# A change to a kernel

A Trainium2 kernel in Tile. Each change is traced through the code before it is run; then its result is given, and at the end why.

## The inputs

From the reference program:

~~~python
D_MODEL = 1024
BATCH = 1
SEQ = 512
DEPTH = 2
D_MIX = D_MODEL
RWKV_WIDTH = D_MIX // 4
RWKV_HEAD_DIM = 64
RWKV_HEADS = RWKV_WIDTH // RWKV_HEAD_DIM
RWKV_DECAY_RANK = 64
RWKV_A_RANK = 64
RWKV_V_RANK = 32
RWKV_GATE_RANK = 128
RWKV_GN_EPS = 64e-5
S5_WIDTH = D_MIX // 4
S5_GROUP_DIM = 16
S5_GROUPS = S5_WIDTH // S5_GROUP_DIM
S5_STATE = 64
S5_DT_MIN = 0.001
S5_DT_MAX = 0.1
GDN_WIDTH = D_MIX - RWKV_WIDTH - S5_WIDTH
GDN_HEAD_DIM = 128
GDN_HEADS = GDN_WIDTH // GDN_HEAD_DIM
GDN_CONV = 4
GDN_CHUNK = 64
D_FF = 2816
RMS_EPS = 1e-6
L2_EPS = 1e-12
RWKV_SPLITS = (RWKV_WIDTH, RWKV_WIDTH, RWKV_WIDTH, RWKV_DECAY_RANK, RWKV_A_RANK, RWKV_GATE_RANK)
RWKV_COLS = 3 * RWKV_WIDTH + RWKV_DECAY_RANK + RWKV_A_RANK + RWKV_GATE_RANK
S5_COLS = S5_WIDTH
GDN_COLS = 4 * GDN_WIDTH + 2 * GDN_HEADS
P_MAIN = RWKV_COLS + S5_COLS + GDN_COLS
kernel_name = 'hybrid_rwkv7_s5_gdn_macaron_sandwich'
_first_inputs = setup_inputs
_narrow_inputs = setup_inputs
~~~

The reference program's inputs, by name, type and shape:

~~~text
x: float32 [1, 512, 1024]
norm_gain: float32 [2, 6, 1024]
ffn_w1: float32 [2, 2, 1024, 2816]
ffn_w3: float32 [2, 2, 1024, 2816]
ffn_w2: float32 [2, 2, 2816, 1024]
w_in: float32 [2, 1024, 3336]
w_in_vres: float32 [1, 1024, 32]
w_out: float32 [2, 1024, 1024]
rwkv_mu: float32 [2, 1024]
rwkv_w0: float32 [2, 256]
rwkv_w_w2: float32 [2, 64, 256]
rwkv_a0: float32 [2, 256]
rwkv_w_a2: float32 [2, 64, 256]
rwkv_w_g2: float32 [2, 128, 256]
rwkv_k_k: float32 [2, 256]
rwkv_k_a: float32 [2, 256]
rwkv_r_k: float32 [2, 4, 64]
rwkv_ln_w: float32 [2, 256]
rwkv_ln_b: float32 [2, 256]
rwkv_v0: float32 [1, 256]
rwkv_w_v2: float32 [1, 32, 256]
s5_a_re: float32 [2, 16, 64]
s5_a_im: float32 [2, 16, 64]
s5_log_dt: float32 [2, 16]
s5_b_re: float32 [2, 16, 64, 16]
s5_b_im: float32 [2, 16, 64, 16]
s5_c_re: float32 [2, 16, 16, 64]
s5_c_im: float32 [2, 16, 16, 64]
s5_d: float32 [2, 256]
s5_w_glu: float32 [2, 256, 256]
s5_b_glu: float32 [2, 256]
gdn_conv_w: float32 [2, 4, 1536]
gdn_a_log: float32 [2, 4]
gdn_dt_bias: float32 [2, 4]
gdn_norm_w: float32 [2, 128]
~~~

## The kernel

This version passes the check below. Parts that the changes do not touch are left out, as marked.

~~~python
import math
from contextlib import ExitStack
import numpy as np
import concourse.bass as bass
import concourse.tile as tile
from concourse import bacc, mybir
from concourse._compat import with_exitstack
from concourse.bass_utils import run_bass_kernel_spmd
from concourse.masks import make_identity
F32 = mybir.dt.float32
F32R = mybir.dt.float32r
BF16 = mybir.dt.bfloat16
I32 = mybir.dt.int32
AF = mybir.ActivationFunctionType
ALU = mybir.AluOpType
AX = mybir.AxisListType
P = 128
D = 1024
SEQ = 512
HALF = 256
DFF = 2816
NF = DFF // P
KT = D // P
DEPTH = 2
EPS = 1e-6
GN_EPS = 64e-5
L2_EPS = 1e-12
C0 = 0.5 * math.exp(-0.5)
NEG = -30000.0
# ... lines 30 to 34 left out
class Trunk:
    def __init__(self, ctx, tc, io, opts):
        self.tc, self.nc, self.io, self.o = tc, tc.nc, io, opts
        mk = lambda name, bufs, **kw: ctx.enter_context(tc.tile_pool(name=name, bufs=bufs, **kw))
        self.cst = mk("cst", 1)
        self.lay = mk("lay", 1)
        self.res = mk("res", 1)
        self.wts = mk("wts", 3)
        self.ht = mk("ht", 18)
        self.fw = mk("fw", 2)
        self.inp = mk("inp", 1)
        self.mw = mk("mw", 1)
        self.tiny = mk("tiny", 2)
        self.dr = mk("dr", 1, space=bass.MemoryType.DRAM)
        self.ps = mk("ps", 1, space=bass.MemoryType.PSUM)
        self.uid = 0
        self.split_n = 0
        self.state = {}
    def n(self, s):
        self.uid += 1
        return f"{s}_{self.uid}"
    def b4(self, shape, name, dt=F32):
        return self.mw.tile(shape, dt, tag="b4", name=self.n(name), bufs=self.o.get("b4", 8))
    def b2(self, shape, name, dt=F32):
        return self.mw.tile(shape, dt, tag="b2", name=self.n(name), bufs=self.o.get("b2", 11))
    def b1(self, shape, name, dt=F32):
        return self.mw.tile(shape, dt, tag="b1", name=self.n(name), bufs=self.o.get("b1", 7))
    def sm(self, shape, name, dt=F32, bufs=None):
        return self.tiny.tile(shape, dt, tag=name, name=self.n(name), bufs=bufs or 2)
    def mx(self, shape, name):
        return self.ps.tile(shape, F32, tag="mx", name=self.n(name), bufs=3)
    def acc(self, shape, name):
        return self.ps.tile(shape, F32, tag="acc", name=self.n(name), bufs=4)
    def hb(self, shape, name):
        return self.ps.tile(shape, F32, tag="hb", name=self.n(name), bufs=1)
    def band(self, n, width, step, off, name):
        nc = self.nc
        t = self.cst.tile([P, n], F32, name=name, tag=name)
        nc.gpsimd.affine_select(out=t, in_=self.ones[:, :n], pattern=[[-step, n]], compare_op=ALU.is_ge, fill=0.0,
                                base=-off, channel_multiplier=1)
        nc.gpsimd.affine_select(out=t, in_=t, pattern=[[step, n]], compare_op=ALU.is_ge, fill=0.0,
                                base=off + width - 1, channel_multiplier=-1)
        return t
    def constants(self):
        nc, c = self.nc, self.cst
        self.ident = c.tile([P, P], F32, name="ident", tag="ident")
        make_identity(nc, self.ident)
        self.ones = c.tile([P, P], F32, name="ones", tag="ones")
        nc.gpsimd.memset(self.ones, 1.0)
        self.mhalf = c.tile([P, 4], F32, name="mhalf", tag="mhalf")
        nc.gpsimd.memset(self.mhalf, -0.5)
        self.maskK = c.tile([P, 2, P], F32, name="maskK", tag="maskK")
        self.maskB = c.tile([P, 2, P], F32, name="maskB", tag="maskB")
        for t, b, sgn in ((self.maskK[:, 0], -1, 1), (self.maskK[:, 1], 0, 1), (self.maskB[:, 0], -1, 1)):
            nc.gpsimd.affine_select(out=t, in_=self.ones, pattern=[[1, P]], compare_op=ALU.is_ge, fill=0.0, base=b,
                                    channel_multiplier=-1)
        nc.gpsimd.tensor_scalar(self.maskB[:, 1], self.maskK[:, 1], -1.0, 0.0, ALU.mult, ALU.add)
        self.triu = self.maskK[:, 1]
        self.identb = c.tile([P, P], BF16, name="identb", tag="identb")
        nc.vector.tensor_copy(self.identb, self.ident)
        self.negm = c.tile([P, P], BF16, name="negm", tag="negm")
# ... lines 96 to 100 left out
        self.id16 = c.tile([64, 16, 16], F32, name="id16", tag="id16")
        nc.gpsimd.memset(self.id16, 0.0)
        nc.gpsimd.memset(self.id16.rearrange("p a b -> p (a b)")[:, 0:256:17], 1.0)
    def params(self, l):
        nc, io = self.nc, self.io
        L = {}
        rows = self.lay.tile([P, P], F32, tag="rows", name=self.n("rows"), bufs=1)
        nc.gpsimd.memset(rows, 0.0)
        def put(r, ap, n):
            nc.sync.dma_start(out=rows[r:r + n], in_=ap)
# ... lines 111 to 125 left out
        lt = self.lay.tile([P, 2], F32, tag="lt", name=self.n("lt"), bufs=1)
        nc.sync.dma_start(out=lt[R_LDT:R_LDT + 8], in_=io["s5_log_dt"][l].rearrange("(p t) -> p t", t=2))
        nc.vector.tensor_copy(rows[R_LDT:R_LDT + 8].rearrange("p (t n) -> p t n", t=2),
                              lt[R_LDT:R_LDT + 8].unsqueeze(2).to_broadcast([8, 2, 64]))
        pt = self.mx([P, P], "prmt")
        nc.tensor.transpose(pt, rows, self.ident)
        pr = self.lay.tile([P, P], F32, tag="pr", name=self.n("pr"), bufs=2)
        nc.vector.tensor_copy(pr, pt)
        hf = self.lay.tile([P, 24], F32, tag="hf", name=self.n("hf"), bufs=2)
        nc.vector.tensor_scalar(hf[:, 0:22], pr[:, 0:22], 0.5, None, ALU.mult)
        omm = self.lay.tile([P, 10], F32, tag="omm", name=self.n("omm"), bufs=2)
        nc.vector.tensor_scalar(omm[:, 0:8], pr[:, 0:8], -1.0, 1.0, ALU.mult, ALU.add)
        nc.vector.tensor_scalar(omm[:, 8:10], pr[:, R_KA:R_KA + 2], -0.5, 1.0, ALU.mult, ALU.add)
        L.update(pr=pr, hf=hf, omm=omm)
        def t(tag, shape, src, bufs=1):
            tl = self.lay.tile(shape, F32, tag=tag, name=self.n(tag), bufs=bufs)
            nc.sync.dma_start(out=tl, in_=src)
            return tl
        wa = self.lay.tile([P, 256], F32, tag="wa", name=self.n("wa"), bufs=1)
        nc.sync.dma_start(out=wa[0:64], in_=io["rwkv_w_w2"][l])
# ... lines 146 to 160 left out
        L["dtb"] = t("dtb", [P, 4], io["gdn_dt_bias"][l].partition_broadcast(P))
        m = 40 if l > 0 else 8
        wt = self.lay.tile([P, 8, 40], F32, tag="wt", name=self.n("wt"), bufs=1)
        if l > 0:
            nc.sync.dma_start(out=wt[:, :, 0:32], in_=io["w_in_vres"][l - 1].rearrange("(k p) c -> p k c", p=P))
        nc.sync.dma_start(out=wt[:, :, m - 8:m], in_=io["w_in"][l][:, 3328:3336].rearrange("(k p) c -> p k c", p=P))
        th = self.lay.tile([P, 8, 40], F32R, tag="th", name=self.n("th"), bufs=1)
        tl = self.lay.tile([P, 8, 40], F32R, tag="tl", name=self.n("tl"), bufs=1)
        nc.scalar.activation(th[:, :, :m], wt[:, :, :m], AF.Copy)
        nc.vector.tensor_tensor(tl[:, :, :m], wt[:, :, :m], th[:, :, :m].bitcast(F32), ALU.subtract)
        L.update(th=th, tl=tl, m=m)
        self.L = L
        return L
    def weight(self, src, shape):
        nc = self.nc
        raw = self.wts.tile([P] + shape, F32, tag="raw", name=self.n("raw"))
        nc.sync.dma_start(out=raw, in_=src)
        hi = self.wts.tile([P] + shape, F32R, tag="whi", name=self.n("whi"))
        lo = self.wts.tile([P] + shape, F32R, tag="wlo", name=self.n("wlo"))
        nc.scalar.activation(hi, raw, AF.Copy)
        self.split_n += 1
        k = self.o.get("pool_every", 4)
        eng = nc.gpsimd if k and self.split_n % k == 0 else nc.vector
        eng.tensor_tensor(lo, raw, hi.bitcast(F32), ALU.subtract)
        return hi, lo
    def mm3(self, out, lh, ll, rh, rl, start, stop):
        mm = self.nc.tensor.matmul
        mm(out, lh, rh, start=start, stop=False)
        mm(out, lh, rl, start=False, stop=False)
        mm(out, ll, rh, start=False, stop=stop)
    def rstd(self, ss, n, scale, eps, name):
        nc = self.nc
        t = self.sm([P, n], name + "v")
        nc.gpsimd.tensor_scalar(t, ss, scale, eps, ALU.mult, ALU.add)
        r = self.sm([P, n], name + "r")
        nc.gpsimd.tensor_tensor(r, t, self.mhalf[:, :n], ALU.pow)
        return r
    def prenorm(self, h, grow):
        nc, pr = self.nc, self.L["pr"]
        xs = []
        for i in range(2):
            x = self.x[2 * h + i]
            s = self.b4([P, D], "xs")
            ss = self.sm([P, 1], "ss")
            nc.scalar.activation(s, x, AF.Square, accum_out=ss)
            r = self.rstd(ss, 1, 1.0 / D, EPS, "pn")
            nc.vector.tensor_scalar(s, x, r, None, ALU.mult)
            xs.append(s)
        hi, lo = [], []
        for k2 in range(KT // 2):
            pt = self.acc([P, 2, HALF], "xt")
            for kk in range(2):
                k = 2 * k2 + kk
                for i in range(2):
                    nc.tensor.transpose(pt[:, kk, i * P:(i + 1) * P], xs[i][:, k * P:(k + 1) * P], self.ident)
            for kk in range(2):
                k = 2 * k2 + kk
                a = self.ht.tile([P, HALF], F32R, tag="ht", name=self.n("hth"))
                b = self.ht.tile([P, HALF], F32R, tag="ht", name=self.n("htl"))
                nc.scalar.activation(a, pt[:, kk], AF.Copy, scale=pr[:, grow + k:grow + k + 1])
                nc.vector.scalar_tensor_tensor(b, pt[:, kk], pr[:, grow + k:grow + k + 1], a.bitcast(F32), ALU.mult,
                                               ALU.subtract)
                hi.append(a)
                lo.append(b)
        return hi, lo
    def postnorm(self, accs, h, gain, half):
        nc = self.nc
        for i in range(2):
            x = self.x[2 * h + i]
            ss = self.sm([P, 2], "pss")
            for d in range(2):
                junk = self.fw.tile([P, 512], BF16, tag="junk", name=self.n("junk"), bufs=1)
                nc.scalar.activation(junk, accs[i][d], AF.Square, accum_out=ss[:, d:d + 1])
            s1 = self.sm([P, 1], "ps1")
            nc.gpsimd.tensor_tensor(s1, ss[:, 0:1], ss[:, 1:2], ALU.add)
            f = 4.0 if half else 1.0
            r = self.rstd(s1, 1, f / D, f * EPS, "po")
            for d in range(2):
                t = self.b2([P, 512], "pt")
                nc.vector.scalar_tensor_tensor(t, accs[i][d], r, gain[:, d * 512:(d + 1) * 512], ALU.mult, ALU.mult)
                nc.vector.tensor_tensor(x[:, d * 512:(d + 1) * 512], x[:, d * 512:(d + 1) * 512], t, ALU.add)
    def gain(self, l, i):
        t = self.b4([P, D], "gain")
        self.nc.sync.dma_start(out=t, in_=self.io["norm_gain"][l, i].partition_broadcast(P))
        return t
    def ffn(self, l, b, h):
        nc, io = self.nc, self.io
        hi, lo = self.prenorm(h, R_G0 if b == 0 else R_G4)
        w1, w3, w2 = io["ffn_w1"][l, b], io["ffn_w3"][l, b], io["ffn_w2"][l, b]
        accs = None
        def up(f):
            pb = self.hb([P, 2, HALF], "ph")
            for j, w in enumerate((w1, w3)):
                wh, wl = self.weight(w[:, f * P:(f + 1) * P].rearrange("(k p) f -> p k f", p=P), [KT, P])
                for k in range(KT):
                    self.mm3(pb[:, j], wh[:, k], wl[:, k], hi[k], lo[k], k == 0, k == KT - 1)
            t = self.fw.tile([P, HALF], F32, tag="gt", name=self.n("gt"))
            nc.scalar.activation(t, pb[:, 0], AF.Tanh, scale=0.5)
            u = self.fw.tile([P, HALF], F32, tag="gu", name=self.n("gu"))
            nc.vector.scalar_tensor_tensor(u, t, 1.0, pb[:, 0], ALU.add, ALU.mult)
            nc.vector.tensor_tensor(u, u, pb[:, 1], ALU.mult)
            gh = self.fw.tile([P, HALF], F32R, tag="gh", name=self.n("gh"))
            gl = self.fw.tile([P, HALF], F32R, tag="gl", name=self.n("gl"))
            nc.scalar.activation(gh, u, AF.Copy, scale=0.5)
            nc.vector.scalar_tensor_tensor(gl, u, 0.5, gh.bitcast(F32), ALU.mult, ALU.subtract)
            return gh, gl
        def down(f, g):
            wh, wl = self.weight(w2[f * P:(f + 1) * P, :], [D])
            for i in range(2):
                for d in range(2):
                    self.mm3(accs[i][d], g[0][:, i * P:(i + 1) * P], g[1][:, i * P:(i + 1) * P],
                             wh[:, d * 512:(d + 1) * 512], wl[:, d * 512:(d + 1) * 512], f == 0, f == NF - 1)
        g = up(0)
        for f in range(1, NF + 1):
            g2 = up(f) if f < NF else None
            if accs is None:
                accs = [[self.acc([P, 512], "acc") for d in range(2)] for i in range(2)]
            down(f - 1, g)
            g = g2
        self.postnorm(accs, h, self.gain(l, 1 if b == 0 else 5), True)
    def proj(self, l, h):
        nc, io, L = self.nc, self.io, self.L
# ... lines 283 to 285 left out
        I = {}
        m = L["m"]
        pt = self.acc([P, HALF], "pt")
        for k in range(KT):
            self.mm3(pt[:m], L["th"][:, k, :m], L["tl"][:, k, :m], hi[k], lo[k], k == 0, k == KT - 1)
        I["ba"] = self.inp.tile([40, HALF], F32, tag="ba", name=self.n("ba"))
        nc.scalar.activation(I["ba"][:m], pt[:m], AF.Copy)
        def pair(c):
            pb = self.acc([P, 2, HALF], "pp")
            for j in range(2):
                c0 = (c + j) * P
                wh, wl = self.weight(w[:, c0:c0 + P].rearrange("(k p) f -> p k f", p=P), [KT, P])
                for k in range(KT):
                    self.mm3(pb[:, j], wh[:, k], wl[:, k], hi[k], lo[k], k == 0, k == KT - 1)
            return pb
        inp = lambda tag, shape: self.inp.tile(shape, F32, tag=tag, name=self.n(tag))
        I["rk"] = inp("rk", [P, 4, HALF])
        I["v"] = inp("v", [P, 2, HALF])
        I["wag"] = inp("wag", [P, 2, HALF])
        if h == 0:
            self.cr = self.lay.tile([P, 8], F32, tag="cr", name=self.n("cr"), bufs=2)
            self.cg = self.lay.tile([P, 12, 3], F32, tag="cg", name=self.n("cg"), bufs=2)
        for c in range(0, 8, 2):
            pb = pair(c)
            ext = self.b2([P, 2, HALF + 1], "ext")
            if h == 0:
                nc.gpsimd.memset(ext[:, :, 0:1], 0.0)
            else:
                nc.gpsimd.tensor_scalar(ext[:, :, 0:1], self.cr[:, c:c + 2].unsqueeze(2), 1.0, 0.0, ALU.mult, ALU.add)
            nc.scalar.activation(ext[:, :, 1:], pb, AF.Copy)
# ... lines 316 to 318 left out
            for j in range(2):
                i = c + j
                dst = I["rk"][:, i] if i < 4 else I["v"][:, i - 4] if i < 6 else I["wag"][:, i - 6]
                t = self.b1([P, HALF], "c1")
                nc.scalar.activation(t, pb[:, j], AF.Copy, scale=omm[:, i:i + 1])
                nc.vector.scalar_tensor_tensor(dst, ext[:, j, 0:HALF], pr[:, R_MU + i:R_MU + i + 1], t, ALU.mult, ALU.add)
        pb = pair(8)
# ... lines 326 to 330 left out
        I.update(qk=qk, v2=v2)
        for c in (4, 6, 0, 2, 8, 10):
            pb = pair(10 + c)
            ext = self.b2([P, 2, HALF + 3], "exg")
            if h == 0:
                nc.gpsimd.memset(ext[:, :, 0:3], 0.0)
            else:
                nc.gpsimd.tensor_scalar(ext[:, :, 0:3], self.cg[:, c:c + 2], 1.0, 0.0, ALU.mult, ALU.add)
            nc.scalar.activation(ext[:, :, 3:], pb, AF.Copy)
            if h == 0:
                nc.gpsimd.tensor_scalar(self.cg[:, c:c + 2], ext[:, :, HALF:HALF + 3], 1.0, 0.0, ALU.mult, ALU.add)
            for j in range(2):
                i = c + j
                cw = lambda q: pr[:, R_CONV + 12 * q + i:R_CONV + 12 * q + i + 1]
                a = self.b1([P, HALF], "cv")
                nc.scalar.activation(a, pb[:, j], AF.Copy, scale=cw(3))
                for q in range(3):
                    nc.vector.scalar_tensor_tensor(a, ext[:, j, q:q + HALF], cw(q), a, ALU.mult, ALU.add)
                t = self.b1([P, HALF], "ct")
                nc.scalar.activation(t, a, AF.Tanh, scale=0.5)
                dst = qk[:, i, 1] if i < 4 else qk[:, i - 4, 0] if i < 8 else v2[:, i - 8]
                nc.vector.scalar_tensor_tensor(dst, t, 1.0, a, ALU.add, ALU.mult)
        gw = inp("gw", [P, 2, 512])
        I["gw"] = gw
        pg = [self.acc([P, 512], "pg") for _ in range(2)]
        for kq in range(4):
            wh, wl = self.weight(w[256 * kq:256 * kq + 256, 2816:3328].rearrange("(k p) f -> p k f", p=P), [2, 512])
            for kk in range(2):
                k = 2 * kq + kk
                for i in range(2):
                    s = slice(i * P, (i + 1) * P)
                    self.mm3(pg[i], hi[k][:, s], lo[k][:, s], wh[:, kk], wl[:, kk], k == 0, k == KT - 1)
        for i in range(2):
            t = self.b2([P, 512], "tg")
            nc.scalar.activation(t, pg[i], AF.Tanh, scale=0.5)
            nc.vector.scalar_tensor_tensor(t, t, 1.0, pg[i], ALU.add, ALU.mult)
            nc.gpsimd.tensor_tensor(gw[:, i].rearrange("p (h c) -> p h c", h=4), t.rearrange("p (h c) -> p h c", h=4),
                                    L["nw"].unsqueeze(1).to_broadcast([P, 4, P]), ALU.mult)
        return I
    def inverse(self, AT, name):
        nc = self.nc
        NH = 8
        scr = self.dr.tile([P, NH, P], F32, tag=name + "scr", name=self.n("scr"), bufs=1)
        nc.sync.dma_start(out=scr, in_=AT)
        blk = self.b1([64, 16, 16], "blk")
        sv = scr.rearrange("(b j) h (e i) -> b h j e i", j=16, i=16)
        for b in range(8):
            nc.sync.dma_start(out=blk[b * NH:(b + 1) * NH], in_=sv[b, :, :, b, :])
        X0 = self.b1([64, 16, 16], "X0")
        tmp = self.b1([64, 16, 16], "tmp")
        nc.vector.tensor_copy(X0, self.id16)
        for j in range(15):
# ... lines 383 to 387 left out
        XT = self.b1([64, 16, 16], "XT")
        nc.vector.tensor_copy(XT, X0.rearrange("p a b -> p b a"))
        res = []
        for nm, src in (("X", X0), ("W", XT)):
            s2 = self.dr.tile([8, NH, 16, 16], F32, tag=name + "s" + nm, name=self.n("s2"), bufs=1)
            nc.sync.dma_start(out=s2.rearrange("b h i k -> (b h) i k"), in_=src)
            xc = self.b1([P, NH, 16], "xc")
            for b in range(8):
                nc.sync.dma_start(out=xc[16 * b:16 * b + 16], in_=s2[b].rearrange("h i k -> i h k"))
            xb = self.b4([P, NH, 8, 16], "xb" + nm)
            nc.gpsimd.tensor_tensor(xb, xc.unsqueeze(2).to_broadcast([P, NH, 8, 16]),
                                    self.bd16.unsqueeze(1).unsqueeze(3).to_broadcast([P, NH, 8, 16]), ALU.mult)
            res.append(xb.rearrange("p h b k -> p h (b k)"))
        X, W = res
        for bs, mask in ((16, self.m16), (32, self.m32)):
            q = 64 // bs
            for g in range(2):
# ... lines 405 to 409 left out
                Y = self.b1([P, 4, q, bs], "Y")
# ... lines 411 to 415 left out
                nc.vector.tensor_tensor(xe, xe, pz.rearrange("p h q k -> p (h q) k"), ALU.subtract)
                pt = self.mx([P, 4, P], "ptx")
                for h in hs:
                    nc.tensor.transpose(pt[:, h - 4 * g], X[:, h], self.ident)
                nc.scalar.activation(W[:, 4 * g:4 * g + 4], pt, AF.Copy)
        for g in range(2):
# ... lines 422 to 424 left out
            Y = self.b1([P, 4, 64], "Y2")
# ... lines 426 to 431 left out
    def rwkv(self, l, h, I, mixT):
        nc, L = self.nc, self.L
# ... lines 434 to 459 left out
        gref = self.sm([P, 2, 2], "gref")
        nc.scalar.activation(gref, cum[:, :, :, 64], AF.Exp, scale=-C0)
        ref = self.sm([P, 2, 2], "ref")
        nc.vector.tensor_copy(ref, cum[:, :, :, 64])
        nc.vector.tensor_tensor(cum, cum, ref.unsqueeze(3).to_broadcast([P, 2, 2, P + 1]), ALU.subtract)
        Gp = self.b2([P, 2, 2, P + 1], "Gp")
        nc.scalar.activation(Gp, cum, AF.Exp, scale=-C0)
        Gn = self.b2([P, 2, 2, P], "Gn")
        nc.scalar.activation(Gn, cum[:, :, :, 1:], AF.Exp, scale=C0)
        gend = self.sm([P, 2, 2], "gend")
        nc.vector.tensor_copy(gend, Gp[:, :, :, P])
# ... lines 471 to 474 left out
        nc.scalar.activation(sq, kr, AF.Square)
        ar = self.b4([P, 2, 2, 2, P], "ar")
        be = self.b2([P, 2, 2, P], "be")
        ka = self.b2([P, 2, 2, P], "ka")
# ... lines 479 to 503 left out
        if l == 0:
            nc.sync.dma_start(out=self.vf[h], in_=v)
        else:
            vf = self.b2([P, 2, HALF], "vf")
            nc.sync.dma_start(out=vf, in_=self.vf[h])
# ... lines 509 to 512 left out
            for j in range(2):
                nc.scalar.activation(tv[:, j], pv[:, j], AF.Tanh, bias=hf[:, R_V0 + j:R_V0 + j + 1], scale=0.5)
            nc.gpsimd.tensor_tensor(vf, vf, v, ALU.subtract)
            f2 = lambda t: t.rearrange("p j t -> p (j t)")
# ... lines 517 to 522 left out
        for src, dst, sc in ((be, bn, -1.0), (ka, kn, 1.0), (vv, vn, 1.0)):
            pt = self.mx([P, 2, 2, P], "ptn")
            for c in range(2):
                for j in range(2):
                    nc.tensor.transpose(pt[:, c, j], src[:, j, c], self.ident)
            nc.scalar.activation(dst.rearrange("p c (j k) -> p c j k", j=2), pt, AF.Copy, scale=sc)
        AT = self.b4([P, 8, P], "AT")
        AB = self.b4([P, 8, P], "AB")
        RV = self.b2([P, 2, 256], "RV")
        YV = self.b2([P, 2, 256], "YV")
        for c in range(2):
            AK = self.b4([P, 2, 2, 2, P], "AK")
            for o in range(2):
                q = slice(64 * o, 64 * o + 64)
                pk = self.mx([P, 2, 2, P], "pk")
                for j in range(2):
# ... lines 539 to 556 left out
        W = self.inverse(AT, "r")
        for c in range(2):
            first = h == 0 and c == 0
            if not first:
                S0 = self.b1([P, 2, P], "S0")
                for j in range(2):
                    nc.vector.tensor_scalar(S0[:, j], self.Sr[:, j], gref[:, j, c:c + 1], None, ALU.mult)
# ... lines 564 to 566 left out
                R = self.b1([P, 256], "R")
                nc.vector.tensor_tensor(R, p1, RV[:, c], ALU.add)
            else:
                R = RV[:, c]
# ... lines 571 to 573 left out
            SA = self.b1([P, 256], "SA")
# ... lines 575 to 577 left out
            for j in range(2):
                s = slice(j * P, (j + 1) * P)
                nc.tensor.matmul(p3[:, j], kn[:, c, s], vn[:, c, s], start=True, stop=False)
                nc.tensor.matmul(p3[:, j], bn[:, c, s], SA[:, s], start=False, stop=True)
            Sn = self.lay.tile([P, 2, P], F32, tag="Sr", name=self.n("Sr"), bufs=2)
            if first:
                t = p3
            else:
                t = self.b1([P, 2, P], "St")
                nc.vector.tensor_tensor(t, p3, S0, ALU.add)
            bdm = self.hmask
# ... lines 589 to 592 left out
            for j in range(2):
                if not first:
                    nc.tensor.matmul(p4[:, j * P:(j + 1) * P], ar[:, j, c, 1], S0[:, j], start=True, stop=False)
                for o in range(2):
                    hd = 2 * j + o
                    nc.tensor.matmul(p4[:, 64 * hd:64 * hd + 64], AB[:, 4 * c + hd], SA[:, 64 * hd:64 * hd + 64],
                                     start=first, stop=first or o == 1)
            y = self.b1([P, 4, 64], "y")
            nc.vector.tensor_tensor(y, p4.rearrange("p (h k) -> p h k", h=4), YV[:, c].rearrange("p (h k) -> p h k", h=4), ALU.add)
            bc = lambda t: t.unsqueeze(2).to_broadcast([P, 4, 64])
# ... lines 603 to 605 left out
            nc.vector.tensor_tensor(y, y, bc(s1), ALU.add)
            ysq = self.b1([P, 4, 64], "ysq")
            nc.scalar.activation(ysq, y, AF.Square)
            s2 = self.sm([P, 4], "gs2")
            nc.vector.tensor_reduce(s2, ysq, axis=AX.X, op=ALU.add)
            r = self.rstd(s2, 4, 1.0 / 64, GN_EPS, "gn")
            nc.vector.tensor_tensor(y, y, bc(r), ALU.mult)
            yf = y.rearrange("p h k -> p (h k)")
            nc.gpsimd.tensor_tensor(yf, yf, L["lnw"], ALU.mult)
            nc.gpsimd.tensor_tensor(yf, yf, L["lnb"], ALU.add)
            bo = self.b1([P, 4, 64], "bo")
            nc.gpsimd.tensor_tensor(bo, vn[:, c].rearrange("p (h k) -> p h k", h=4), bc(sb[:, c]), ALU.mult)
            nc.gpsimd.tensor_tensor(yf, yf, bo.rearrange("p h k -> p (h k)"), ALU.add)
            pg = self.mx([P, 256], "pg")
            nc.tensor.matmul(pg, sg[:, c * P:(c + 1) * P], L["wg2"], start=True, stop=True)
            nc.vector.tensor_tensor(yf, yf, pg, ALU.mult)
            pt = self.mx([P, 2, P], "pty")
            for j in range(2):
                nc.tensor.transpose(pt[:, j], yf[:, j * P:(j + 1) * P], self.ident)
            nc.scalar.activation(mixT[:, 0:2, c * P:(c + 1) * P], pt, AF.Copy)
    def newton(self, x, shape, name):
        nc = self.nc
        t = self.sm(shape, name + "t", I32)
        nc.vector.tensor_scalar(t, x.bitcast(I32), 1, None, ALU.logical_shift_right)
        y = self.sm(shape, name + "y")
        nc.vector.tensor_scalar(y.bitcast(I32), t, -1.0, float(0x5F3759DF), ALU.mult, ALU.add)
        a = self.sm(shape, name + "a")
        for _ in range(4):
            nc.vector.scalar_tensor_tensor(a, y, -0.5, x, ALU.mult, ALU.mult)
            nc.vector.tensor_tensor(a, a, y, ALU.mult)
            nc.vector.scalar_tensor_tensor(y, a, 1.5, y, ALU.add, ALU.mult)
        return y
    def gdn(self, l, h, I, mixT):
        nc, L = self.nc, self.L
        qk, v2, gw = I["qk"], I["v2"], I["gw"]
        bo = L["m"] - 8
        pt = self.mx([P, 2, 8], "pba")
        for c in range(2):
            nc.tensor.transpose(pt[:, c], I["ba"][bo:bo + 8, c * P:(c + 1) * P], self.ident[bo:bo + 8, bo:bo + 8])
        sm = lambda name: self.sm([P, 2, 4], name)
        beta = sm("beta")
        nc.scalar.activation(beta, pt[:, :, 0:4], AF.Tanh, scale=0.5)
        nc.vector.tensor_scalar(beta, beta, 0.5, 0.5, ALU.mult, ALU.add)
        bcl = lambda t: t.unsqueeze(1).to_broadcast([P, 2, 4])
        xa = sm("xa")
        nc.vector.tensor_tensor(xa, pt[:, :, 4:8], bcl(L["dtb"]), ALU.add)
        ab = sm("ab")
        nc.vector.scalar_tensor_tensor(ab, xa, -1.0, xa, ALU.mult, ALU.max)
        e = sm("ge")
        nc.scalar.activation(e, ab, AF.Exp, scale=-1.0)
        d = sm("gd")
        nc.vector.tensor_scalar(d, e, 2.0, None, ALU.add)
# ... lines 658 to 694 left out
        nc.vector.tensor_scalar(m, pn.rearrange("p a b c -> p (a b c)"), 4.0 * L2_EPS * L2_EPS, None, ALU.max)
        rs = self.newton(m, [P, 16], "nw")
        rk, rq = rs[:, 0:8], rs[:, 8:16]
        sk = self.sm([P, 8], "sk")
# ... lines 699 to 707 left out
        AT = self.b4([P, 8, P], "ATg")
        AQ = self.b4([P, 8, P], "AQg")
        kd = self.b4([P, 8, P], "kd")
        vs = self.b4([P, 8, P], "vs")
        for c in range(2):
            tk = slice(c * P, (c + 1) * P)
            h4 = slice(4 * c, 4 * c + 4)
            pd = self.mx([P, 4, P], "pd")
            for hd in range(4):
                nc.tensor.matmul(pd[:, hd], gf[:, 4 * c + hd:4 * c + hd + 1].to_broadcast([P, P]), self.triu, start=True, stop=False)
                nc.tensor.matmul(pd[:, hd], self.identb, self.negm, start=False, stop=True)
            DT = self.b2([P, 4, P], "DT")
# ... lines 720 to 731 left out
            for src, dst, sc in ((lambda hd: qk[:, hd, 0, tk], kd, kds), (lambda hd: v2[:, hd, tk], vs, sk)):
                pt = self.mx([P, 4, P], "ptg")
                for hd in range(4):
                    nc.tensor.transpose(pt[:, hd], src(hd), self.ident)
                nc.vector.tensor_tensor(dst[:, h4], pt, bch(sc[:, h4]), ALU.mult)
        W = self.inverse(AT, "g")
        for c in range(2):
            first = h == 0 and c == 0
            tk = slice(c * P, (c + 1) * P)
            h4 = slice(4 * c, 4 * c + 4)
            if not first:
                S = self.Sg
# ... lines 744 to 746 left out
                R = self.b2([P, 4, P], "Rg")
# ... lines 748 to 752 left out
            else:
                R = vs[:, h4]
# ... lines 755 to 762 left out
            Sn = self.lay.tile([P, 4, P], F32, tag="Sg", name=self.n("Sg"), bufs=2)
            if first:
                nc.scalar.activation(Sn, p5, AF.Copy)
            else:
                nc.vector.tensor_tensor(Sn, p5, Sd, ALU.add)
            o = self.b2([P, 4, P], "og")
            if not first:
                p3 = self.mx([P, 4, P], "g3")
                for hd in range(4):
# ... lines 772 to 776 left out
            if first:
                nc.scalar.activation(o, p4, AF.Copy)
            else:
                nc.vector.tensor_tensor(o, p4, o, ALU.add)
            self.Sg = Sn
            osq = self.b2([P, 4, P], "osq")
            ss = self.sm([P, 4], "oss")
            for hd in range(4):
                nc.scalar.activation(osq[:, hd], o[:, hd], AF.Square, accum_out=ss[:, hd:hd + 1])
            nc.gpsimd.tensor_tensor(ss, ss, rq2[:, h4], ALU.mult)
            r = self.rstd(ss, 4, 1.0 / P, EPS, "on")
            nc.gpsimd.tensor_tensor(r, r, rqs[:, h4], ALU.mult)
            for hd in range(4):
                nc.vector.scalar_tensor_tensor(o[:, hd], o[:, hd], r[:, hd:hd + 1], gw[:, c, hd * P:(hd + 1) * P], ALU.mult, ALU.mult)
            pt = self.mx([P, 4, P], "pto")
            for hd in range(4):
                nc.tensor.transpose(pt[:, hd], o[:, hd], self.ident)
            nc.scalar.activation(mixT[:, 4:8, tk], pt, AF.Copy)
    def cmul(self, outr, outi, ar, ai, br, bi, shape):
        nc = self.nc
        t1 = self.b1(shape, "cm1")
        t2 = self.b1(shape, "cm2")
        nc.vector.tensor_tensor(outr, ar, br, ALU.mult)
        nc.vector.tensor_tensor(t1, ai, bi, ALU.mult)
        nc.vector.tensor_tensor(outi, ar, bi, ALU.mult)
        nc.vector.tensor_tensor(t2, ai, br, ALU.mult)
        nc.vector.tensor_tensor(outr, outr, t1, ALU.subtract)
        nc.vector.tensor_tensor(outi, outi, t2, ALU.add)
    def exp_acc(self, x, name):
        nc = self.nc
        t = lambda s: self.sm([P, 8], name + s, bufs=1)
        M = 12582912.0
# ... lines 809 to 822 left out
    def sincos(self, x, name):
        nc = self.nc
        t = lambda s: self.sm([P, 8], name + s, bufs=1)
        M = 12582912.0
# ... lines 827 to 848 left out
    def s5_setup(self, l):
        nc, io, L = self.nc, self.io, self.L
        pr = L["pr"]
        t8 = lambda s: self.sm([P, 8], "s5" + s, bufs=1)
        TT = lambda o, a, b, op: nc.vector.tensor_tensor(o, a, b, op)
# ... lines 854 to 884 left out
        T = self.b2([P, 8, NC5], "cosT")
        U = self.b2([P, 8, NC5], "sinT")
# ... lines 887 to 901 left out
        self.m4 = self.lay.tile([P, 8], F32, tag="m4", name=self.n("m4"), bufs=2)
# ... lines 903 to 943 left out
        Q = [[self.b4([P, 4, 5, 32], "Q") for _ in range(2)] for _ in range(2)]
# ... lines 945 to 947 left out
        for j in range(5):
            for z in range(2):
                for g in range(2):
                    q = slice(64 * g, 64 * g + 64)
                    for hp in range(2):
                        nc.gpsimd.tensor_scalar(Q[z][hp][q, :, j, 16 * g:16 * g + 16], cur[z][q, 4 * hp:4 * hp + 4],
                                                1.0 - 2 * z, 0.0, ALU.mult, ALU.add)
            if j < 4:
                nx = (self.b1([P, 8, 16], "Qcr"), self.b1([P, 8, 16], "Qci"))
                self.cmul(nx[0], nx[1], b16(abr), b16(abi), cur[0], cur[1], [P, 8, 16])
                cur = nx
# ... lines 959 to 961 left out
        for hp in range(2):
# ... lines 963 to 970 left out
            K = self.b2([P, 4, P], "K5")
            nc.gpsimd.tensor_tensor(K, self.ident.unsqueeze(1).to_broadcast([P, 4, P]),
                                    pr[:, R_D + 4 * hp:R_D + 4 * hp + 4].unsqueeze(2).to_broadcast([P, 4, P]), ALU.mult)
            for s in range(4):
                q = slice(32 * s, 32 * s + 32)
                nc.vector.tensor_tensor(K[q, :, 32 * s:], K[q, :, 32 * s:], pk[q, :, 0:P - 32 * s], ALU.add)
            nc.sync.dma_start(out=W5[:, 4 * hp:4 * hp + 4, 4], in_=K)
    def s5(self, l, h, I, mixT):
        nc, L = self.nc, self.L
# ... lines 980 to 982 left out
        scr = self.dr.tile([4, 32, 8, NC5], F32, tag="s5u", name=self.n("s5u"), bufs=1)
# ... lines 984 to 988 left out
        T = self.b2([P, 8, NC5], "T5")
        U = self.b2([P, 8, NC5], "U5")
        M = self.b2([P, 8, NC5], "M5")
# ... lines 992 to 1002 left out
        V = nc.vector.tensor_tensor
        G = nc.gpsimd.tensor_tensor
# ... lines 1005 to 1010 left out
        X = [self.b2([P, 8, NC5 + 1], "X5r"), self.b2([P, 8, NC5 + 1], "X5i")]
        if h == 0:
            for z in range(2):
                nc.gpsimd.memset(X[z][:, :, 0:1], 0.0)
        else:
            for z, Z in enumerate((Zr, Zi)):
                nc.vector.tensor_copy(X[z][:, :, 0], self.xc[z])
# ... lines 1018 to 1030 left out
        if h == 0:
            self.xc = [self.lay.tile([P, 8], F32, tag=f"xc{z}", name=self.n("xc"), bufs=1) for z in range(2)]
            for z in range(2):
                nc.vector.tensor_copy(self.xc[z], X[z][:, :, NC5])
        py = self.mx([P, 8, NC5], "y5")
        for p2 in range(4):
            lx = self.b4([P, 2, 3, P], "lx5")
            nc.sync.dma_start(out=lx, in_=W5[:, 2 * p2:2 * p2 + 2, 2:5])
            for p in range(2):
# ... lines 1040 to 1046 left out
        V(s2, s1, py, ALU.mult)
        nc.scalar.activation(s2, s2, AF.Tanh, scale=math.sqrt(2.0 / math.pi))
        nc.vector.scalar_tensor_tensor(f(s1), f(s2), 1.0, f(py), ALU.add, ALU.mult)
        scz = self.dr.tile([4, 8, 32, NC5], F32, tag="s5z", name=self.n("s5z"), bufs=1)
# ... lines 1051 to 1061 left out
        for j in range(2):
            nc.scalar.activation(tg[:, j].rearrange("p t c -> p (t c)"), pz[:, j], AF.Tanh, bias=hf[:, R_BG + j:R_BG + j + 1],
                                 scale=0.25)
        g1 = lambda t: t.rearrange("p j t c -> p (j t c)")
        nc.vector.scalar_tensor_tensor(g1(tg), g1(tg), 1.0, g1(z2), ALU.add, ALU.mult)
        nc.scalar.activation(mixT[:, 2:4].rearrange("p j (c t) -> p j t c", t=CH5), tg, AF.Copy, scale=0.25)
    def mix(self, l, h, I):
        mixT = self.inp.tile([P, KT, HALF], F32, tag="mixT", name=self.n("mixT"))
        self.rwkv(l, h, I, mixT)
        self.gdn(l, h, I, mixT)
        self.s5(l, h, I, mixT)
        if self.o.get("debug"):
            self.nc.sync.dma_start(out=self.io[f"mix{l}"][h], in_=mixT)
        return mixT
    def outp(self, l, h, mixT):
        nc, io = self.nc, self.io
        accs = [[self.acc([P, 512], "acc") for d in range(2)] for i in range(2)]
        for k in range(KT):
            a = self.ht.tile([P, HALF], F32R, tag="ht", name=self.n("mh"))
            b = self.ht.tile([P, HALF], F32R, tag="ht", name=self.n("ml"))
            nc.scalar.activation(a, mixT[:, k], AF.Copy)
            nc.vector.tensor_tensor(b, mixT[:, k], a.bitcast(F32), ALU.subtract)
            wh, wl = self.weight(io["w_out"][l][k * P:(k + 1) * P, :], [D])
            for i in range(2):
                s = slice(i * P, (i + 1) * P)
                for d in range(2):
                    e = slice(d * 512, (d + 1) * 512)
                    self.mm3(accs[i][d], a[:, s], b[:, s], wh[:, e], wl[:, e], k == 0, k == KT - 1)
        self.postnorm(accs, h, self.gain(l, 3), False)
    def run(self):
        nc, io, o = self.nc, self.io, self.o
        self.x = []
        for t in range(4):
            xt = self.res.tile([P, D], F32, tag=f"x{t}", name=f"x{t}")
            nc.sync.dma_start(out=xt, in_=io["x"][0, t * P:(t + 1) * P, :])
            self.x.append(xt)
        self.constants()
        self.hmask = self.cst.tile([P, P], F32, name="hmask", tag="hmask")
        nc.vector.tensor_copy(self.hmask.rearrange("p (h k) -> p h k", h=2), self.hind.unsqueeze(2).to_broadcast([P, 2, 64]))
        self.vf = [self.dr.tile([P, 2, HALF], F32, name=f"vf{h}", tag=f"vf{h}") for h in range(2)]
        self.s5w = [self.dr.tile([P, 8, 5, P], F32, name=f"s5w{l}", tag=f"s5w{l}") for l in range(DEPTH)]
        s5t = [[self.dr.tile([P, 512], F32, name=f"s5t{l}{i}", tag=f"s5t{l}{i}") for i in range(3)] for l in range(DEPTH)]
        self.s5t = {(l, i): s5t[l][i] for l in range(DEPTH) for i in range(3)}
        ff = o.get("ffn", True)
        depth = o.get("depth", DEPTH)
        def A(l, h):
            if ff:
                self.ffn(l, 0, h)
        def B(l, h):
            if ff:
                self.ffn(l, 1, h)
        Ls = {0: self.params(0)}
        A(0, 0)
        I0 = self.proj(0, 0)
        self.s5_setup(0)
        for l in range(depth):
            m0 = self.mix(l, 0, I0)
            A(l, 1)
            I1 = self.proj(l, 1)
            m1 = self.mix(l, 1, I1)
            self.outp(l, 0, m0)
            B(l, 0)
            if l + 1 < depth:
                Lc = self.L
                Ls[l + 1] = self.params(l + 1)
                A(l + 1, 0)
                I0 = self.proj(l + 1, 0)
                self.s5_setup(l + 1)
                Ln, self.L = self.L, Lc
            self.outp(l, 1, m1)
            B(l, 1)
            if l + 1 < depth:
                self.L = Ln
        for t in range(4):
            nc.sync.dma_start(out=io["out"][0, t * P:(t + 1) * P, :], in_=self.x[t])
@with_exitstack
def tile_trunk(ctx: ExitStack, tc: tile.TileContext, io, opts):
    Trunk(ctx, tc, io, opts).run()
NAMES = (
    "x", "norm_gain", "ffn_w1", "ffn_w3", "ffn_w2", "w_in", "w_in_vres", "w_out", "rwkv_mu", "rwkv_w0", "rwkv_w_w2", "rwkv_a0",
    "rwkv_w_a2", "rwkv_w_g2", "rwkv_k_k", "rwkv_k_a", "rwkv_r_k", "rwkv_ln_w", "rwkv_ln_b", "rwkv_v0", "rwkv_w_v2", "s5_a_re",
    "s5_a_im", "s5_log_dt", "s5_b_re", "s5_b_im", "s5_c_re", "s5_c_im", "s5_d", "s5_w_glu", "s5_b_glu", "gdn_conv_w", "gdn_a_log",
    "gdn_dt_bias", "gdn_norm_w",
)
def kernel(**inputs):
    arrays = {n: np.ascontiguousarray(np.asarray(inputs[n])) for n in NAMES}
    nc = bacc.Bacc("TRN2", target_bir_lowering=False, num_devices=1)
    io = {n: nc.dram_tensor(f"in_{n}", a.shape, mybir.dt.from_np(a.dtype), kind="ExternalInput").ap() for n, a in arrays.items()}
    io["out"] = nc.dram_tensor("out_0_dram", arrays["x"].shape, mybir.dt.from_np(arrays["x"].dtype), kind="ExternalOutput").ap()
    with tile.TileContext(nc) as tc:
        tile_trunk(tc, io, {})
    r = run_bass_kernel_spmd(nc, [{f"in_{n}": a for n, a in arrays.items()}], core_ids=[0])
    return r.results[0]["out_0_dram"]
~~~

## The check

Each version is built for the chip and then run in the instruction-level simulator with its race detector on. The run must end, and the outputs must be finite and agree with the reference within bounds. A version can fail by a data race, a semaphore race, a deadlock, NaN or inf, wrong values, a read of memory that it has not written, or a refusal by the build. The simulator fills memory that was never written with NaN and refuses most reads of bytes that still belong to an earlier tile. Tile gives a tile its slot at its first write; tiles of one tag take their slots in the order in which the code first writes them, while other ready work may be reordered; a deadlock over slots is found when the kernel is built. The race detector takes semaphore waits and drains, with what follows from them, as order. Queue order serves between TensorE's matmuls and transposes, except in the row-tile case below; on another engine it does not order a compute instruction's write after an earlier compute instruction's read, whatever the distance. It also counts as data races, when nothing orders them, two engines on one PSUM bank and 32-partition quadrant, reads included; two matmuls from different row tiles of one tiling mode into one bank and quadrant; and two Pool instructions in which different Q7 cores both read or both write the same 16 partitions, the cores being counted from each operand's start partition. A wait on an engine's compute instruction covers its earlier compute instructions. Most reads of SBUF or PSUM bytes last written under another tensor's name are refused, padding included.

## Change 1, to the kernel above

~~~diff
--- before.py
+++ after.py
@@ -62,11 +62,11 @@
     def sm(self, shape, name, dt=F32, bufs=None):
         return self.tiny.tile(shape, dt, tag=name, name=self.n(name), bufs=bufs or 2)
     def mx(self, shape, name):
-        return self.ps.tile(shape, F32, tag="mx", name=self.n(name), bufs=3)
+        return self.ps.tile(shape, F32, tag="mx", name=self.n(name), bufs=self.o.get("mx",3))
     def acc(self, shape, name):
         return self.ps.tile(shape, F32, tag="acc", name=self.n(name), bufs=4)
     def hb(self, shape, name):
-        return self.ps.tile(shape, F32, tag="hb", name=self.n(name), bufs=1)
+        return self.ps.tile(shape, F32, tag="hb" if self.o.get("hb",1) else "mx", name=self.n(name), bufs=self.o.get("hb",1) or self.o["mx"])
     def band(self, n, width, step, off, name):
         nc = self.nc
         t = self.cst.tile([P, n], F32, name=name, tag=name)
@@ -200,7 +200,7 @@
         xs = []
         for i in range(2):
             x = self.x[2 * h + i]
-            s = self.b4([P, D], "xs")
+            s = self.fw.tile([P, D], F32, tag="xs", name=self.n("xs"), bufs=2)
             ss = self.sm([P, 1], "ss")
             nc.scalar.activation(s, x, AF.Square, accum_out=ss)
             r = self.rstd(ss, 1, 1.0 / D, EPS, "pn")
@@ -235,12 +235,13 @@
             nc.gpsimd.tensor_tensor(s1, ss[:, 0:1], ss[:, 1:2], ALU.add)
             f = 4.0 if half else 1.0
             r = self.rstd(s1, 1, f / D, f * EPS, "po")
+            t = self.fw.tile([P, D], F32, tag="xs", name=self.n("pt"), bufs=2)
             for d in range(2):
-                t = self.b2([P, 512], "pt")
-                nc.vector.scalar_tensor_tensor(t, accs[i][d], r, gain[:, d * 512:(d + 1) * 512], ALU.mult, ALU.mult)
-                nc.vector.tensor_tensor(x[:, d * 512:(d + 1) * 512], x[:, d * 512:(d + 1) * 512], t, ALU.add)
+                e = slice(d * 512, (d + 1) * 512)
+                nc.vector.scalar_tensor_tensor(t[:, e], accs[i][d], r, gain[:, e], ALU.mult, ALU.mult)
+                nc.vector.tensor_tensor(x[:, e], x[:, e], t[:, e], ALU.add)
     def gain(self, l, i):
-        t = self.b4([P, D], "gain")
+        t = self.fw.tile([P, D], F32, tag="gain", name=self.n("gain"), bufs=1)
         self.nc.sync.dma_start(out=t, in_=self.io["norm_gain"][l, i].partition_broadcast(P))
         return t
     def ffn(self, l, b, h):
~~~

### Trace

1. The diff, hunk by hunk.
 - `mx`: the buffer count becomes `self.o.get("mx",3)`. PSUM tag "mx".
 - `hb`: tag and count become option-dependent. PSUM tag "hb" or "mx".
 - `prenorm`: `s` of shape [P, 1024] F32 moves from tag "b4" in `mw` to a new tag "xs" in `fw`, bufs=2.
 - `postnorm`: `t` becomes one [P, 1024] tile per `i` in tag "xs" (bufs=2), sliced by `e`. It was a [P, 512] tile in "b2" per `d`.
 - `gain`: moves from "b4" to a new tag "gain" in `fw`, bufs=1.

2. PSUM. `kernel` calls `tile_trunk(tc, io, {})`, so `self.o` is the empty dict. `mx` therefore gets 3 buffers, `hb` gets tag "hb" and `1 or ...` = 1, and `self.o["mx"]` is never evaluated because `or` stops at 1. The total is 3 + 4 + 1 = 8 banks, all that PSUM has. Nothing changes here.

3. `prenorm` operands. ScalarE writes `s` (Square), then `tensor_scalar(s, x, r, None, ALU.mult)` overwrites it, then the transposes read `xs[i][:, k*P:(k+1)*P]` for k = 0..7, that is columns 0..1023. Every column is written first, under the same tile. Both xs tiles are live at once and the tag has 2 slots.

4. `postnorm` operands. For d = 0, `e` is 0:512, and for d = 1 it is 512:1024. The first op writes `t[:, e]` from `accs[i][d]`, `r` and `gain[:, e]`. The second adds `t[:, e]` into `x[:, e]`. Only one tensor operand is in PSUM, and `t[:, e]` is read only after it is written. The values equal the old ones.

5. Could tag "xs" deadlock? First writes in `ffn` go xs0, xs1 (prenorm), then t0, t1 (postnorm). t0 needs xs0 released, which its transposes into the `acc` tiles do, all ahead of the `up` loop. t0 and t1 come after every down matmul. In `run`, `mix(l, 1, I1)` precedes `outp(l, 0, m0)`, and `mixT` appears under one name in pool `inp` with bufs=1, so m1's first write waits for the copies out of m0 in `outp`. Those copies write "ht" tiles and need neither "xs" nor "gain". No xs tile waits for a later one.

6. Tag "gain", one slot: each gain tile is loaded just ahead of its `postnorm`, and its last reader is d = 1, i = 1 there. The next gain DMA waits for that reader. The chain only points backwards.

7. Space in SBUF. Does the growth fit? Pool `fw` held junk (512 × 2 = 1024 B) and gt, gu, gh, gl (4 × 2 × 1024 = 8192 B), 9216 B in all. The new tags add xs 2 × 4096 = 8192 and gain 4096, so +12288 B, giving 21504 B. Is anything returned? "b4" still has `self.o.get("b4", 8)` slots and its size is still set by `ar`, [P,2,2,2,P] = 4096 B. "b2" keeps 11 slots, and its size is set by tiles such as `exg`, [P,2,259] = 2072 B, padded to 2080. Neither tag shrinks by a byte, so the whole 12 KiB is net growth.

8. The sum in bytes per partition, from printed shapes and those fixed by printed uses. All pools are entered on one ExitStack and are open together.
 - `res`: 4 × 4096 = 16384.
 - `wts`: raw, whi, wlo at 4096 × 3 buffers each = 36864.
 - `ht`: 18 × 1024 = 18432.
 - `fw`: 21504.
 - `mw`: b4 8 × 4096 = 32768; b2 11 × 2080 = 22880; b1 7 × 1024 = 7168; together 62816.
 - `inp`: ba 1024, rk 4096, v 2048, wag 2048, gw 4096, mixT 8192. `qk[:, i, 1]` with i to 3 at 256 columns implies 8192, and `v2[:, i - 8]` implies 4096. Together 33792.
 - Running total: 189792.

9. Continuing.
 - `cst`: ident 512, ones 512, mhalf 32 padded, maskK 1024, maskB 1024, identb 256, negm 256, id16 1024, hmask 512 = 5152. Total 194944.
 - `lay`: rows 512, lt 32, pr 1024, hf 192, omm 128, wa 1024, wt/th/tl 3840, dtb 32, cr 64, cg 320, Sr 2048, Sg 4096, m4 64, xc0 and xc1 64 = 13440. Total 208384.
 - Implied by uses in `lay`: lnw and lnb multiply or add on [P, 256], 2048; wg2 gives a 256-column product, 1024; nw 512. That is 3584. Total 211968.
 - `tiny`: the visible tags ss, pnv, pnr, pss, ps1, pov, por, gref, ref, gend, gs2, gnv, gnr, beta, xa, ab, ge, gd, sk, oss, onv, onr are 22 tags × 2 × 32 = 1408, and nwt, nwy, nwa at 64 × 2 add 384. Total 213760.

10. The limit. The Trainium skill's SBUF page gives 224 KiB per partition less a 16 KiB descriptor carveout, about 208 KiB = 212992 B. The lower bound of step 9 is 768 B above it. That margin alone is thin, and the placement of a few implied tiles (qk, v2, lnw) rests on partly hidden allocations in `proj` and `params`.

11. What the lower bound leaves out all adds to it. The GLU weight, the value-residual weight, the S5 input held from `pb = pair(8)`, the inverse masks bd16/m16/m32 and the bufs=1 scalars of `s5_setup`, `exp_acc` and `sincos` are allocated in omitted lines. The first three would be about 2048, 1024 and 2048 B from their widths, putting the total near 219000 B, some 6 KB over. The same sum for the earlier code is about 12288 B lower, near 206.6 KB, which fits under 212992 with roughly 6 KB free. That agrees with a version that passes, and it leaves less than the 12 KiB the change asks for.

12. Weighing. Dataflow, PSUM and slot order hold up. The fault is space: the new `fw` tags add 12288 B per partition while "b4" and "b2" keep all their slots. It would be met at build time, on every schedule, before any instruction runs. The forecast is a build refusal for lack of SBUF space, with some doubt because of hidden allocations.

Verdict before the run: the build refuses it (chance of passing: 9 in 100).

### Result

The version was refused by the build.

~~~text
ValueError: Not enough space for pool "mw" with 61.34375 kb per partition, max_allocated=0 in MemoryType.SB. There was 57.03125 kb per partition left
  Pool allocated at kernel.py:38
  line 1153, in kernel: tile_trunk(tc, io, {})
~~~

## Trying a fix

Steps 7 and 8 found it: their 62816 B for "mw" are the message's 61.34375 kb, against 57.03125 left, 4416 B short, with "tiny" likely still to place. A repair must return up to the added 12288 B; a third "wts" slot each for raw, whi and wlo is exactly that.

~~~diff
--- before.py
+++ after.py
@@ -40,5 +40,5 @@
         self.lay = mk("lay", 1)
         self.res = mk("res", 1)
-        self.wts = mk("wts", 3)
+        self.wts = mk("wts", 2)
         self.ht = mk("ht", 18)
         self.fw = mk("fw", 2)
~~~

Three 4096 B tags lose one slot each, so the SBUF total returns to that of the passing version. Every printed caller consumes one `weight` result before asking for the next, so one set must be live and two slots cannot deadlock; cutting "b4" would rest on hidden lifetimes. The remaining risk is a fault in the new "xs" or "gain" order that the refusal hid, which steps 5 and 6 make unlikely. Chance of passing: 90 in 100.

The patched version passed the check.

The run confirms that the space returned is enough for the build and that the "xs" and "gain" slots pass the check; the patched version was not run on a chip. It cures the space fault and gives up the third slot of raw, whi and wlo, so less loading of weights ahead. "must return up to" is a safe bound, not the need. The argument that two slots cannot deadlock looked only at the printed callers of `weight`; for the left-out lines it rests on the run. `ht` has two slots beyond `prenorm`'s 16 tiles, too little alone.

## Why change 1 failed

The deciding rule, from the message, is that a pool's whole reservation must fit in what is left. Moving a tile out of a shared tag saves nothing unless that tag's `bufs` or its largest tile falls. Before the change, `xs`, `pt` and `gain` borrowed slots that the mixers' tiles had already paid for, so they added no bytes of their own.

On a chip. The build refuses this version, so no program exists and nothing reaches a chip.

The trace in hindsight. The forecast was right. Step 7 decided it, and step 8's total for "mw" agrees with the message.

Steps 8 to 11 rested in part on sizes whose allocations are in left-out lines, and step 11 on guessed tiles. The result bears out the refusal that step 10 left in some doubt. With a limit of about 212,800 B, the message puts the pools ahead of "mw" at about 154,400 B if `tiny` was not yet placed. The trace's figures without "mw" and the listed 1792 B of `tiny`, with step 11's 2048, 1024 and 2048 B added, give 154272 B.

The refusal names only space, so it said nothing of the slot order of steps 5 and 6. The patched version keeps those tags and passed, which agrees with them.

To carry over. When a change moves tiles out of a shared pool tag into new tags, add the new slots in full and subtract nothing unless the old tag's buffer count or largest tile also falls. Compare the net growth with the space the pools have left per partition.
